# A change to a kernel

A Trainium2 kernel in raw Bass. Each change is traced through the code before it is run; then its result is given, and at the end why.

## The inputs

From the reference program:

~~~python
D_MODEL = 1024
BATCH = 1
SEQ = 256
DEPTH = 4
GRID_W = 64
CTX_LEN = 256
N_MIXERS = 3
N_A = (DEPTH + 2) // 3
N_B = (DEPTH + 1) // 3
N_C = DEPTH // 3
NORM_EPS = 1e-6
ROPE_BASE = 10000.0
Q_BLOCK = 128
NEG_INF = -1e30
MOD_GAIN = 0.5
A_HEADS = 8
A_Q_RANK = 512
A_KV_RANK = 256
A_NOPE = 128
A_ROPE = 64
A_VDIM = 128
A_WIDTH = A_HEADS * A_VDIM
A_IN = A_Q_RANK + A_KV_RANK + A_ROPE + A_WIDTH
B_HEADS = 16
B_KV_HEADS = 4
B_GROUP = B_HEADS // B_KV_HEADS
B_HDIM = 64
B_WINDOW = 128
B_BLOCK = 128
B_WIDTH = B_HEADS * B_HDIM
B_KVW = B_KV_HEADS * B_HDIM
B_IN = B_WIDTH + 2 * B_KVW + B_WIDTH
C_WIDTH = D_MODEL
C_ORDER = 2
C_SHORT = 3
C_BANDS = 16
C_EMB = 1 + 2 * C_BANDS
C_FFN = 64
C_TARGET = 1e-2
C_FAST = 0.3
C_SLOW = 1.5
C_MIN_DECAY = math.log(C_TARGET) / C_SLOW
C_MAX_DECAY = math.log(C_TARGET) / C_FAST
C_FILTER_GAIN = 0.1
C_IN = (C_ORDER + 1) * C_WIDTH + C_WIDTH
DEPTH_2 = 1
CHUNK = 64
D_POOL = D_MODEL // 2
POOL_WINDOWS = (2, 4, 8, 16)
D_MLSTM = D_MODEL // 2
def setup_inputs(seed=0):
    out = dict(first_inputs(seed))
    for name, value in second_inputs(seed + 1).items():
        if name != "x":
            out[name + "_2"] = value
    return out
def setup_inputs(seed=0):
    import zlib
    import numpy as np
    out = dict(_drawn_inputs(seed))
    spreads = {}
    factors = {'g_pre': 4.435,
     'g_post': 3.992,
     'a_g_q': 8.0,
     'a_g_kv': 3.86,
     'b_sink': 8.0,
     'c_conv_b': 3.661,
     'c_f_freq': 8.0,
     'b_rg_2': 15.549,
     'b_re_2': 41.656,
     'g_head_2': 4.256,
     'pool_scale_2': 3.17}
    for name, (base, spread) in spreads.items():
        noise = np.random.default_rng([zlib.crc32(name.encode()), seed]).standard_normal(out[name].shape)
        drawn = base * np.exp(spread * noise) if base else spread * noise
        out[name] = __import__('jax').numpy.asarray(drawn.astype(out[name].dtype))
    for name, factor in factors.items():
        out[name] = (out[name] * factor).astype(out[name].dtype)
    return out
~~~

## The kernel

This version passes the check below. Parts that the changes do not touch are left out, as marked.

~~~python
import math
from contextlib import ExitStack, contextmanager
import numpy as np
import concourse.bass as bass
# ... lines 5 to 10 stand in the diff
P = 128
D = 1024
KD = D // P
N = 256
NX = N // P
NT = 2 * NX
# ... lines 17 to 22 stand in the diff
A_H, A_QR, A_KVR, A_NOPE, A_ROPE, A_V = 8, 512, 256, 128, 64, 128
B_H, B_KVH, B_HD, B_WINDOW = 16, 4, 64, 128
# ... lines 25 to 30 left out
POOL_PAD = 16
M_H, M_HD = 4, 128
# ... lines 33 to 43 left out
    at, out = 0, {}
# ... lines 45 to 82 left out
    table, at = [], 0
    for name, _ in panel_plan():
# ... lines 85 to 95 left out
        self.sem, self.total, self.base = sem, 0, 0
    def one(self):
        self.total += 1
        return 1
# ... lines 100 to 102 left out
    def at(self, n):
        return self.base + n
class Core:
# ... lines 106 to 115 left out
    def sig(self, name):
        if name not in self.signals:
            self.signals[name] = Signal(self.stack.enter_context(self.nc.semaphore(name)))
        return self.signals[name]
# ... lines 120 to 130 left out
        before = sum(1 for j in range(i + 1) if slot_of(j) == s)
# ... lines 132 to 148 left out
    def vec(self, name, a=0, b=None):
        lo, hi = VEC[name]
        return self.vecs[:, lo + a:(hi if b is None else lo + b)]
# ... lines 152 to 172 stand in the diff
        landed = m.sig("constants_landed")
        @block.sync
        def _(sp):
            for dst, src in ((m.vecs, "vecs"), (m.cst, "cst")):
                sp.dma_start(dst[:], m.dram[src]).then_inc(landed.sem, landed.sixteen())
            sp.dma_start(m.rows[:], m.dram["rows"]).then_inc(landed.sem, landed.sixteen())
            for i in range(6 - MOD_SLOTS):
                m.issue(sp, i)
        @block.scalar
        def _(act):
            act.wait_ge(landed.sem, landed.at(16 * 3))
            nc.scalar.activation(m.cond[:], m.vec("cond"), ACT.Exp, scale=-1.0) \
                .then_inc(m.sig("act_chain").sem, m.sig("act_chain").one())
        @block.vector
        def _(dve):
            s = m.sig("dve_chain")
            dve.wait_ge(m.sig("act_chain").sem, m.sig("act_chain").at(1))
            nc.vector.memset(m.cond_wide[:], 0.0)
            after(dve, nc.vector.tensor_scalar(m.cond[:], m.cond[:], 1.0, None, ALU.add), s)
            after(dve, nc.vector.reciprocal(m.cond[:], m.cond[:]), s)
            after(dve, nc.vector.tensor_tensor(m.cond_wide[:, :, 0:2], m.cond[:].rearrange("p (s k) -> p k s", s=2),
                                               m.vec("cond").rearrange("p (s k) -> p k s", s=2), ALU.mult), s)
def enter_layer(m, layer, projection=None):
    nc, ps = m.nc, m.ps
    out_panels = m.take(2, projection, projection) if projection else []
# ... lines 198 to 201 left out
    norm = slice(NORM, NORM + NT)
    with ExitStack() as own:
        m.mod_slots = [m.sb(f"mod_slot{i}", [P, SLOT], own) for i in range(MOD_SLOTS)]
        given = m.sb("mod_given", [P, 4 * D], own)
        row = m.hT[:].rearrange("p k t -> p (k t)")[:, 0:3 * D]
        with m.step() as block:
            landed, chunk, chunk_read = m.sig("mod_given_landed"), m.sig("mod_chunk_in_psum"), m.sig("mod_chunk_read")
            cols, gates = m.sig("mod_columns_in_psum"), m.sig("mod_gate_in_psum")
# ... lines 210 to 212 left out
            def _(sp):
# ... lines 214 to 216 left out
                if projection:
# ... lines 218 to 229 left out
            def _(pe):
                if projection:
# ... lines 232 to 249 left out
                if projection:
# ... lines 251 to 255 left out
                def turn_columns(which):
# ... lines 257 to 260 left out
                    last.then_inc(cols.sem, cols.one())
                pe.wait_ge(chunk_read.sem, chunk_read.at(4))
                turn_columns(0)
                for n in range(2):
                    pe.wait_ge(chunk_read.sem, chunk_read.at(5 + n))
                    for s in range(2):
                        nc.tensor.matmul(ps[4 + 2 * s + n][:, :], m.mod_sel[:, s, :],
                                         row[:, 2 * D + n * 512:2 * D + (n + 1) * 512], start=True, stop=True) \
# ... lines 269 to 271 left out
            def _(dve):
                chain = m.sig("dve_chain")
                if projection:
                    for t in range(NT):
                        one = slice(t, t + 1)
# ... lines 277 to 284 stand in the diff
                            after(dve, nc.vector.scalar_tensor_tensor(out=y, in0=bank(t, n)[:, :], scalar=m.rstd[:, one],
# ... lines 286 to 292 left out
                def add_given(n):
# ... lines 294 to 296 left out
                    if n >= 4:
                        after(dve, add, chain)
                        add = nc.vector.tensor_tensor(part, part, given[:, 3 * D + (n - 4) * 512:3 * D + (n - 3) * 512],
                                                      ALU.mult)
                    add.then_inc(chunk_read.sem, chunk_read.one())
                dve.wait_ge(landed.sem, landed.at(16))
# ... lines 303 to 310 stand in the diff
                        j = which * KD + 4 * half
# ... lines 312 to 316 left out
                for s in range(2):
                    nc.vector.scalar_tensor_tensor(out=m.scale1[:, s, :], in0=m.scale1[:, s, :], scalar=1.0,
                                                   in1=m.vec("g_pre", layer * KD, (layer + 1) * KD),
                                                   op0=ALU.add, op1=ALU.mult)
            @block.scalar
            def _(act):
                chain = m.sig("act_chain")
                def square_x(t):
                    after(act, nc.scalar.activation(m.scratch[:, 0, :], m.x[:, t, :], ACT.Square,
                                                    accum_out=m.sums[:, NORM + t:NORM + t + 1]), chain)
                for t in range(NT):
                    if projection:
                        act.wait_ge(ready.sem, ready.at(t + 1))
                        for n in range(2):
# ... lines 331 to 337 stand in the diff
                    else:
                        act.wait_ge(tokens.sem, tokens.at(16 * NT))
                        square_x(t)
                if projection:
# ... lines 342 to 348 stand in the diff
                        nc.scalar.activation(m.gate[:, s, n * 512:(n + 1) * 512], ps[4 + 2 * s + n][:, :], ACT.Copy)
def norm_to_channels(m, tiles, out, scale, shift, by_token=None):
    nc, ps = m.nc, m.ps
    normed_at = (lambda t: m.scratch[:, t % 2, :]) if by_token is None else (lambda t: by_token[0][:, t, :])
    with m.step() as block:
# ... lines 354 to 356 left out
        def _(act):
            for t in range(tiles):
# ... lines 359 to 362 left out
                else:
                    for k in range(4, 8):
                        last = nc.scalar.activation(out[:, k, t * P:(t + 1) * P],
                                                    ps[(2 * t + 1) % 4][:, (k - 4) * P:(k - 3) * P],
                                                    ACT.Identity, scale=scale(t // NX, k),
# ... lines 368 to 370 left out
        def _(dve):
            for t in range(tiles + 1):
                if t < tiles:
                    if t >= 2:
                        dve.wait_ge(turned.sem, turned.at(2 * (t - 2) + 2))
                    if by_token is None:
                        last = nc.vector.tensor_scalar(normed_at(t), m.x[:, t, :], m.rstd[:, NORM + t:NORM + t + 1], None,
                                                       ALU.mult)
                    else:
                        last = nc.vector.scalar_tensor_tensor(out=normed_at(t), in0=m.x[:, t, :],
                                                              scalar=m.rstd[:, NORM + t:NORM + t + 1],
                                                              in1=by_token[1][:], op0=ALU.mult, op1=ALU.mult)
                    last.then_inc(normed.sem, normed.one())
                if t >= 1:
                    u = t - 1
                    dve.wait_ge(turned.sem, turned.at(2 * u + 1))
                    for k in range(4):
# ... lines 388 to 391 left out
                        elif shift is None:
                            last = nc.vector.tensor_scalar(dst, src, scale(u // NX, k), None, ALU.mult)
                        else:
                            last = nc.vector.tensor_scalar(dst, src, scale(u // NX, k), shift(u // NX, k), ALU.mult, ALU.add)
                    last.then_inc(taken[0].sem, taken[0].one())
        @block.tensor
        def _(pe):
            for t in range(tiles):
                pe.wait_ge(normed.sem, normed.at(t + 1))
                for half in range(2):
                    if t >= 2:
                        pe.wait_ge(taken[half].sem, taken[half].at(t - 1))
                    for k in range(4):
                        last = nc.tensor.transpose(ps[(2 * t + half) % 4][:, k * P:(k + 1) * P],
                                                   normed_at(t)[:, (4 * half + k) * P:(4 * half + k + 1) * P], m.ident[:, :])
                    last.then_inc(turned.sem, turned.one())
class Gates:
    def __init__(self, m, n_tok, tmp, banks=(4, 5, 6, 7)):
        self.m, self.n, self.tmp, self.banks = m, n_tok, tmp, banks
# ... lines 411 to 427 left out
        nc, chain, t = self.m.nc, self.m.sig("dve_chain"), self.tmp[:, g % 2, 0:self.n]
# ... lines 429 to 437 left out
    nc, chain = m.nc, m.sig("dve_chain")
# ... lines 439 to 449 left out
def attention(m, own, heads, streams, scale, score_parts, v_of, together=1, mask=None, sink=None):
# ... lines 451 to 460 left out
    at = lambda u, q: NX * u + q + 1
    with m.step() as block:
# ... lines 463 to 466 left out
        def _(pe):
            for step in range(U + LAG + 1):
# ... lines 469 to 495 left out
                if 0 <= u < U and u % together == together - 1:
# ... lines 497 to 500 left out
                    for kt in keys(units[u][1]):
                        for i in range(together):
                            u_i = together * w + i
                            h, s = units[u_i]
                            last = nc.tensor.matmul(ps[6 + w % 2][rows * i:rows * (i + 1), 0:N], v_of(h, kt),
                                                    probsT[:, u_i % (2 * together), kt, :],
                                                    start=kt == keys(s)[0], stop=kt == NT - 1)
                    last.then_inc(outed.sem, outed.one())
        @block.scalar
        def _(act):
            for step in range(U + LAG):
                if step < U:
# ... lines 513 to 518 left out
                    for q in range(NX):
                        bias = neg_max[:, b, q:q + 1]
                        if sink is not None:
                            nc.scalar.activation(esink[:, b, q:q + 1], sink[:, h:h + 1], ACT.Exp, bias=bias)
                        nc.scalar.activation(probs[:, b, q, first:512], scores(u, q)[:, first:512], ACT.Exp, scale=scale,
# ... lines 524 to 536 left out
        def _(dve):
            chain = m.sig("dve_chain")
            for step in range(U + LAG + 1):
                if step < U:
# ... lines 541 to 548 left out
                    if sink is None:
                        last = nc.vector.tensor_scalar(neg_max[:, b, :], neg_max[:, b, :], -scale, None, ALU.mult)
                    else:
                        last = nc.vector.tensor_scalar(neg_max[:, b, :], neg_max[:, b, :], -scale, m.neg_sink[:, h:h + 1],
# ... lines 553 to 572 left out
def project_out(m, name, tiles, gated):
# ... lines 574 to 576 left out
    norm = slice(NORM, NORM + tiles)
    with m.step() as block:
        ready, squares, added = m.sig("projected_in_psum"), m.sig("squares_summed"), m.sig("residual_added")
        @block.sync
        def _(sp):
            for i in panels:
                sp.wait_ge(ready.sem, ready.at(tiles))
                m.load_next(sp, i)
        @block.tensor
        def _(pe):
            for i in panels:
                pe.wait_ge(*m.loaded(i))
            for t in range(tiles):
                for n, i in enumerate(panels):
                    for k in range(KD):
                        last = nc.tensor.matmul(bank(t, n)[:, :], m.gT[:, k, t * P:(t + 1) * P],
                                                m.slot(i)[:, k * 512:(k + 1) * 512], start=k == 0, stop=k == KD - 1)
                last.then_inc(ready.sem, ready.one())
        @block.scalar
        def _(act):
            chain = m.sig("act_chain")
            for t in range(tiles):
                if gated:
                    act.wait_ge(ready.sem, ready.at(t + 1))
                    for n in range(2):
# ... lines 602 to 614 stand in the diff
            for t in range(tiles):
                one = slice(t, t + 1)
                if gated:
# ... lines 618 to 625 stand in the diff
                    part = m.x[:, t, n * 512:(n + 1) * 512]
                    if gated:
                        y = m.scratch[:, 1, n * 512:(n + 1) * 512]
                        after(dve, nc.vector.scalar_tensor_tensor(out=y, in0=bank(t, n)[:, :], scalar=m.rstd[:, one],
# ... lines 630 to 633 left out
                        last = nc.vector.tensor_tensor(part, part, bank(t, n)[:, :], ALU.add)
                    if n == 0:
# ... lines 636 to 643 stand in the diff
    streams = 2 if layer < DEPTH - 1 else 1
# ... lines 645 to 647 left out
    with ExitStack() as own:
# ... lines 649 to 652 left out
        with ExitStack() as early:
            cq = m.sb("cq", [P, NT, A_QR], early)
# ... lines 655 to 665 left out
def latent_inputs(m, layer, streams, cq, ckv, kr2, cqT, ckvT, krT):
# ... lines 667 to 669 left out
    cols = NT + tq
    panels = m.take(4, f"a_cq{layer}", f"a_ckv{layer}", f"a_gate{layer}", f"a_gate{layer}")
    TURN_AFTER = 3
    with m.step() as block:
# ... lines 674 to 677 left out
        width = (A_QR, A_KVR + A_ROPE)
        @block.sync
        def _(sp):
            for n in range(2):
                sp.wait_ge(ready.sem, ready.at(tq + n * NT))
                m.load_next(sp, panels[n])
            for n in range(2):
                sp.wait_ge(gates.ready.sem, gates.ready.at(4 * n + 4))
                m.load_next(sp, panels[2 + n])
        @block.tensor
        def _(pe):
# ... lines 689 to 698 left out
            for g in range(8):
# ... lines 700 to 704 left out
                if 0 <= t < NT:
# ... lines 706 to 714 left out
                    if t < tq:
                        for c in range(4):
                            last = nc.tensor.transpose(b[:, c * P:(c + 1) * P], cq[:, t, c * P:(c + 1) * P], m.ident[:, :])
                    last.then_inc(turned.sem, turned.one())
        @block.scalar
        def _(act):
            for g, (kind, t) in enumerate(groups):
                act.wait_ge(ready.sem, ready.at(g + 1))
                src, c = ps[g % 4], (t + NT if kind == 0 else t)
                nc.scalar.activation((cq if kind == 0 else ckv)[:, t, :], src[:, 0:width[kind]], ACT.Copy)
                w = A_QR if kind == 0 else A_KVR
# ... lines 726 to 732 stand in the diff
                if 0 <= t < NT:
                    act.wait_ge(turned.sem, turned.at(t + 1))
                    a, b, tok = ps[2 * (t % 2)], ps[2 * (t % 2) + 1], slice(t * P, (t + 1) * P)
                    for c in range(2):
                        nc.scalar.activation(ckvT[:, c, tok], a[:, c * P:(c + 1) * P], ACT.Copy,
                                             scale=m.vec("a_g_kv", 2 * j + c, 2 * j + c + 1))
# ... lines 739 to 741 left out
                    if t < tq:
                        for c in range(4):
                            last = nc.scalar.activation(cqT[:, c, tok], b[:, c * P:(c + 1) * P], ACT.Copy,
                                                        scale=m.vec("a_g_q", 4 * j + c, 4 * j + c + 1))
                    last.then_inc(turned_read.sem, turned_read.one())
        @block.vector
        def _(dve):
            chain = m.sig("dve_chain")
            nc.vector.memset(krT[64:P, 0, :], 0.0)
# ... lines 751 to 758 stand in the diff
                    lat = ckv[:, t, 0:A_KVR]
                    kr = ckv[:, t, A_KVR:].rearrange("p (h x c) -> p h x c", h=1, x=2)
                    nc.vector.tensor_scalar(lat, lat, m.rstd[:, t:t + 1], None, ALU.mult)
# ... lines 762 to 767 left out
                    if t < tq:
                        after(dve, last, chain)
                        last = nc.vector.tensor_scalar(cq[:, t, :], cq[:, t, :], m.rstd[:, NT + t:NT + t + 1], None, ALU.mult)
# ... lines 771 to 782 left out
        def _(sp):
            for n, count in enumerate((tq, 2 * tq, 2 * tq + 2 * NT)):
                sp.wait_ge(d_ready.sem, d_ready.at(count))
                m.load_next(sp, panels[n])
# ... lines 787 to 836 left out
        def _(act):
            for a in range(2 * A_H):
                act.wait_ge(a_ready.sem, a_ready.at(a + 1))
                if a < A_H:
                    last = nc.scalar.activation(qnT[:, a, 0:tq * P], ps[a % 4][:, 0:tq * P], ACT.Copy)
                else:
                    last = nc.scalar.activation(knT[:, a - A_H, :], ps[a % 4][:, :], ACT.Copy)
                last.then_inc(a_read.sem, a_read.one())
# ... lines 845 to 896 left out
        def _(sp):
            sp.dma_start(mask[:], m.dram["band"]).then_inc(landed.sem, landed.sixteen())
            for n in range(3):
                sp.wait_ge(ready.sem, ready.at((n + 1) * NT))
                m.load_next(sp, panels[n])
            for n in range(2):
                sp.wait_ge(gates.ready.sem, gates.ready.at(4 * n + 4))
                m.load_next(sp, panels[3 + n])
            sp.wait_ge(landed.sem, landed.at(16))
# ... lines 906 to 923 left out
        def _(act):
            for g in range(8):
                gates.exponential(act, g)
# ... lines 927 to 955 left out
        def _(pe):
            for g, (c, t) in enumerate(groups):
                if g >= 4:
                    pe.wait_ge(read.sem, read.at(g - 3))
                for b in range(4):
                    src = q[:, t, c * 512 + b * P:c * 512 + (b + 1) * P] if c < 2 else \
                        k2[:, t, b].rearrange("p a c -> p (a c)")
                    last = nc.tensor.transpose(ps[g % 4][:, b * P:(b + 1) * P], src, m.ident[:, :])
                last.then_inc(turned.sem, turned.one())
        @block.scalar
        def _(act):
            for g, (c, t) in enumerate(groups):
                act.wait_ge(turned.sem, turned.at(g + 1))
                src = ps[g % 4][:, :].rearrange("p (b t) -> p b t", b=4)
                if c < 2:
                    last = nc.scalar.activation(qT[:, 4 * c:4 * c + 4, t * P:(t + 1) * P], src, ACT.Copy)
                else:
                    for odd in range(2):
                        rows = slice(64 * odd, 64 * odd + 64)
                        last = nc.scalar.activation(kT[rows, odd, :, t * P:(t + 1) * P], src[rows], ACT.Copy)
                last.then_inc(read.sem, read.one())
        @block.vector
        def _(dve):
            nc.vector.memset(kT[64:P, 0], 0.0)
            nc.vector.memset(kT[0:64, 1], 0.0)
# ... lines 981 to 1018 left out
        v, chain, h, rows = self.m.nc.vector, self.m.sig("dve_chain"), self.h[i], self.rows[i]
# ... lines 1020 to 1049 left out
        def _(sp):
            filter_units.load(sp)
            for n in range(6):
                sp.wait_ge(ready.sem, ready.at(4 * n + 4))
                m.load_next(sp, panels[n])
            for n in range(2):
                sp.wait_ge(gates.ready.sem, gates.ready.at(4 * n + 4))
                m.load_next(sp, panels[6 + n])
            sp.wait_ge(filter_units.landed.sem, filter_units.landed.at(64))
# ... lines 1059 to 1150 left out
class Filters:
# ... lines 1152 to 1165 left out
    def pair(self, dve, r, t, order, half):
        v, both, cols = self.m.nc.vector, self.both, slice(half * 512, (half + 1) * 512)
# ... lines 1168 to 1174 left out
def conv_rounds(m, own, filters, dft, idft, kdft, u):
# ... lines 1176 to 1187 left out
    with m.step() as block:
# ... lines 1189 to 1191 left out
        gated, folded = m.sig("convolved_gated"), m.sig("convolved_folded")
        cols = lambda half: slice(half * 512, (half + 1) * 512)
# ... lines 1194 to 1235 left out
        def _(dve):
            chain = m.sig("dve_chain")
            def take(r, s):
# ... lines 1239 to 1247 left out
                nc.vector.tensor_tensor(gate if order == 0 else here, here, gate, ALU.mult).then_inc(gated.sem, gated.one())
# ... lines 1249 to 1267 left out
            dve.wait_ge(gated.sem, gated.at(2 * R))
        @block.gpsimd
        def _(pool):
            for r, (order, half) in enumerate(rounds):
# ... lines 1272 to 1279 left out
                if order == 0:
                    for s in range(2):
                        first, second = (u[:, 2 * s + t, 1, cols(half)] for t in range(2))
                        pool.wait_ge(gated.sem, gated.at(2 * r + s + 1))
# ... lines 1284 to 1300 left out
        def _(sp):
            sp.wait_ge(filters.ready.sem, filters.ready.at(NX * R))
            m.load_next(sp, filters.w3)
            sp.wait_ge(made.sem, made.at(NX * R))
            m.load_next(sp, filters.decay)
# ... lines 1306 to 1311 left out
        def _(pe):
            for g, (t, c) in enumerate(groups):
                if g >= 4:
                    pe.wait_ge(read.sem, read.at(g - 3))
                for b in range(4):
                    k = 4 * c + b
                    last = nc.tensor.transpose(ps[g % 4][:, b * P:(b + 1) * P], u[:, t, 0, k * P:(k + 1) * P], m.ident[:, :])
                last.then_inc(turned.sem, turned.one())
        @block.vector
        def _(dve):
            for g, (t, c) in enumerate(groups):
                dve.wait_ge(turned.sem, turned.at(g + 1))
                dst = m.gT[:, 4 * c:4 * c + 4, t * P:(t + 1) * P]
                back = ps[g % 4][:, :].rearrange("p (b t) -> p b t", b=4)
                nc.vector.tensor_tensor(dst, back[:, :, ::-1] if t % 2 else back, dst, ALU.mult) \
                    .then_inc(read.sem, read.one())
# ... lines 1328 to 1351 left out
def second_inputs(m, own, go, up, qk, qkT, v, zif, tri, causal, counts, poolT, fcum, rbc):
# ... lines 1353 to 1355 left out
    with ExitStack() as mine, m.step() as block:
        sums = [m.sb(f"window{i}", [P, POOL_PAD + N], mine) for i in range(2)]
# ... lines 1358 to 1360 left out
        tmp = m.sb("log_tmp", [P, NX, M_H], mine)
# ... lines 1362 to 1374 left out
        def _(sp):
            for dst, src in ((tri, "tri"), (counts, "counts"), (causal, "causal")):
                sp.dma_start(dst[:], m.dram[src]).then_inc(landed.sem, landed.sixteen())
            for n in range(4):
                sp.wait_ge(ready.sem, ready.at(done_at(n)))
                m.load_next(sp, panels[n])
            sp.wait_ge(gates.ready.sem, gates.ready.at(4))
            m.load_next(sp, panels[4])
            sp.wait_ge(pooled.sem, pooled.at(4))
            m.load_next(sp, panels[5])
# ... lines 1385 to 1432 left out
        def _(act):
            for g, (n, j) in enumerate(groups):
# ... lines 1435 to 1444 left out
                if (n, j) == ("if", NX - 1):
                    act.wait_ge(biased.sem, biased.at(1))
                    after(act, nc.scalar.activation(tmp[:], tmp[:], ACT.Exp), m.sig("act_chain"))
                    nc.scalar.activation(tmp[:], tmp[:], ACT.Ln, bias=1.0).then_inc(softened.sem, softened.one())
            act.wait_ge(conved.sem, conved.at(2 * M_H))
            nc.scalar.activation(expo[:], qkT[:], ACT.Exp, scale=-1.0).then_inc(expd.sem, expd.one())
# ... lines 1451 to 1456 left out
        def _(dve):
# ... lines 1458 to 1464 left out
            nc.vector.tensor_tensor(tmp[:], tmp[:], f_pre, ALU.min).then_inc(biased.sem, biased.one())
            dve.wait_ge(softened.sem, softened.at(1))
            after(dve, nc.vector.tensor_scalar(lf[:], f_pre, 0.0, None, ALU.min), chain)
            nc.vector.tensor_tensor(lf[:], lf[:], tmp[:], ALU.subtract).then_inc(summed.sem, summed.one())
            dve.wait_ge(cum.sem, cum.at(1))
            after(dve, nc.vector.tensor_copy(fcum[:].rearrange("p t h -> p (t h)"), ps[4][:, 0:NX * M_H]), chain)
            nc.vector.tensor_tensor(tmp[:], i_pre, fcum[:], ALU.subtract).then_inc(rin.sem, rin.one())
# ... lines 1472 to 1485 left out
            nc.vector.tensor_copy(rT[:], ps[5][0:M_H, 0:N]).then_inc(rcopied.sem, rcopied.one())
# ... lines 1487 to 1507 left out
def mlstm_heads(m, own, qkT, v, causal, fcum, rbc, go, hmT, ga, gb, poolT):
# ... lines 1509 to 1514 left out
    with ExitStack() as mine, m.step() as block:
# ... lines 1516 to 1518 left out
        cols = m.sb("mlstm_cols", [P, 2, 8], mine)
        hm = m.sb("h_mlstm", [P, NX, M_H, M_HD], mine)
        stats = m.sb("head_stats", [P, 3, NX * M_H], mine)
# ... lines 1522 to 1530 left out
        def _(sp):
            for n in range(4):
                sp.wait_ge(gates.ready.sem, gates.ready.at(4 * n + 4))
                m.load_next(sp, panels[n])
            sp.wait_ge(branch.sem, branch.at(KD))
            m.load_next(sp, panels[4])
        @block.tensor
        def _(pe):
# ... lines 1539 to 1543 left out
            for step in range(U + 1):
                if step < U:
# ... lines 1546 to 1549 left out
                    nc.tensor.matmul(ps[u % 2][:, 0:N], qkT[:, h, t * P:(t + 1) * P], qkT[:, M_H + h, :], start=True, stop=True) \
                        .then_inc(scored.sem, scored.one())
                    gate_products(u)
                if step >= 1:
# ... lines 1554 to 1565 left out
                    for s in range(NX):
                        last = nc.tensor.matmul(ps[4 + u % 2][:, 0:M_HD], swT[:, u % 2, s, :], v[:, s, h * M_HD:(h + 1) * M_HD],
# ... lines 1568 to 1570 left out
            for c in range(KD):
                for k in range(4):
                    last = nc.tensor.matmul(ps[c // 2][:, c % 2 * N:(c % 2 + 1) * N],
                                            m.slot(panels[4])[:, k * D + c * P:k * D + (c + 1) * P],
# ... lines 1575 to 1578 left out
            for h in range(M_H):
                if h >= 2:
                    pe.wait_ge(finished.sem, finished.at(h - 1))
                for t in range(NX):
                    last = nc.tensor.transpose(ps[6 + h % 2][:, t * P:(t + 1) * P], hm[:, t, h, :], m.ident[:, :])
                last.then_inc(back.sem, back.one())
        @block.scalar
        def _(act):
            def take_head(u):
                t, h = units[u]
                act.wait_ge(outed.sem, outed.at(u + 1))
                nc.scalar.activation(hm[:, t, h, :], ps[4 + u % 2][:, 0:M_HD], ACT.Copy).then_inc(taken.sem, taken.one())
            for step in range(U + 1):
                if step < U:
                    u = step
                    act.wait_ge(argued.sem, argued.at(u + 1))
                    nc.scalar.activation(col(u, STAB), col(u, STAB), ACT.Exp, scale=-1.0)
                    if u >= 2:
                        act.wait_ge(turned.sem, turned.at(u - 1))
                    nc.scalar.activation(weight[:, u % 2, :], masked[:, u % 2, :], ACT.Exp, bias=col(u, NEG)) \
# ... lines 1599 to 1606 left out
                    nc.scalar.activation(swT[:, u % 2].rearrange("p s t -> p (s t)"), ps[2 + u % 2][:, 0:N], ACT.Copy) \
                        .then_inc(copied.sem, copied.one())
# ... lines 1609 to 1616 stand in the diff
            for step in range(U + 1):
                if step < U:
# ... lines 1619 to 1627 left out
                if 1 <= step <= U:
# ... lines 1629 to 1632 left out
                    after(dve, nc.vector.scalar_tensor_tensor(out=w, in0=ps[u % 2][:, 0:N], scalar=M_HD ** -0.5, in1=w,
# ... lines 1634 to 1645 left out
            n = NX * M_H
            mean, var, rstd = stats[:, 0, :], stats[:, 1, :], stats[:, 2, :]
            wide = [P, n, M_HD]
            sq = m.scratch[:].rearrange("p a b -> p (a b)")[:, 0:n * M_HD].rearrange("p (n c) -> p n c", n=n)
            after(dve, nc.vector.tensor_reduce(mean, all_h, AX, ALU.add), chain)
            after(dve, nc.vector.tensor_scalar(mean, mean, 1.0 / M_HD, None, ALU.mult), chain)
# ... lines 1652 to 1659 stand in the diff
                dve.wait_ge(back.sem, back.at(h + 1))
                nc.vector.scalar_tensor_tensor(out=hmT[:, h, :], in0=ps[6 + h % 2][:, 0:N], scalar=m.vec("g_head", h, h + 1),
                                               in1=go[:, h, :], op0=ALU.mult, op1=ALU.mult).then_inc(finished.sem, finished.one())
def second_merge(m, hmT, ga, gb):
    nc, ps = m.nc, m.ps
    (panel,) = m.take(1, "s_br_b")
    with m.step() as block:
        ready, used = m.sig("branch_in_psum"), m.sig("branch_used")
        @block.sync
        def _(sp):
            sp.wait_ge(ready.sem, ready.at(KD))
            m.load_next(sp, panel)
        @block.tensor
        def _(pe):
            pe.wait_ge(*m.loaded(panel))
            for c in range(KD):
                if c >= 4:
                    pe.wait_ge(used.sem, used.at(c - 3))
                for k in range(4):
                    last = nc.tensor.matmul(ps[4 + c % 4][:, 0:N], m.slot(panel)[:, k * D + c * P:k * D + (c + 1) * P],
                                            hmT[:, k, :], start=k == 0, stop=k == 3)
                last.then_inc(ready.sem, ready.one())
        @block.vector
        def _(dve):
            chain = m.sig("dve_chain")
# ... lines 1685 to 1693 left out
def route(m, own, h):
# ... lines 1695 to 1697 left out
    m.longest = m.sb("longest_list", [P, 1], own, dt=mybir.dt.int32)
    with ExitStack() as mine:
        g_row = m.sb("g_ffn", [P, D], mine)
# ... lines 1701 to 1703 left out
            def _(sp):
                sp.dma_start(g_row[:], m.dram["g_ffn"]).then_inc(landed.sem, landed.sixteen())
                for i in range(N_DENSE + RING, N_DENSE + MOE_RING):
                    m.issue(sp, i)
                sp.wait_ge(landed.sem, landed.at(16))
        norm_to_channels(m, NX, m.hT, None, None, by_token=(h, g_row))
    w_route = m.vec("w_route").rearrange("p (k c) -> p k c", k=KD)
    with ExitStack() as mine, m.step() as block:
# ... lines 1712 to 1728 left out
        def _(sp):
            sp.dma_start(tri[:], m.dram["tri"]).then_inc(landed.sem, landed.sixteen())
# ... lines 1731 to 1747 left out
        def _(act):
            act.wait_ge(argued.sem, argued.at(1))
            nc.scalar.activation(onehot[:], glog[:], ACT.Exp)
            nc.scalar.activation(c[:, :, 1:2], c[:, :, 0:1], ACT.Exp).then_inc(expd.sem, expd.one())
# ... lines 1752 to 1807 left out
def expert_lists(m, own, h):
# ... lines 1809 to 1820 left out
    with m.step() as block:
# ... lines 1822 to 1910 left out
        def _(act):
# ... lines 1912 to 1917 left out
            def body(pair, more):
                act.wait_ge(mid.sem, pair * 2 + mid.base + 1)
                nc.scalar.activation(hid[:], ps[6][:, :], ACT.Exp, scale=-1.0).then_inc(expd.sem, 1)
# ... lines 1921 to 1974 left out
def expert_overflow(m, own):
# ... lines 1976 to 1985 left out
    with m.step() as block:
# ... lines 1987 to 1993 left out
        def _(sp):
            with sp.If(overflows(sp)):
                sp.dma_start(sel, m.dram["selector"]).then_inc(landed, 16)
                def load(e):
                    for s in range(3):
                        sp.dma_start(m.slots[s][:], m.dram["panels"][bass.ds(e * 3 + N_DENSE + s, 1)]
                                     .rearrange("o p c -> (o p) c")).then_inc(loaded, 16)
                load(0)
                with sp.Fori(1, N_EXP) as e:
                    sp.wait_ge(downed, e)
                    load(e)
# ... lines 2005 to 2042 left out
        def _(act):
            with act.If(overflows(act)):
                for e in range(N_EXP):
                    act.wait_ge(wide, e + 1)
                    nc.scalar.activation(spread[:, e, :], ps[4 + e % 4][:, 0:N], ACT.Copy).then_inc(taken, 1)
                with act.Fori(0, N_EXP) as e:
                    for c in range(4):
                        act.wait_ge(mid, e * 4 + c + 1)
                        nc.scalar.activation(ex[:, c % 2, :], bank(0, c), ACT.Exp, scale=-1.0).then_inc(expd, 1)
        @block.vector
        def _(dve):
            with dve.If(overflows(dve)):
                nc.vector.memset(zero[:], 0.0).then_inc(chain, 1)
                nc.vector.tensor_scalar(left[:], m.place[:], float(SLOTS), None, ALU.is_ge).then_inc(chain, 1)
# ... lines 2057 to 2081 left out
def finish(m):
    nc = m.nc
    with m.step() as block:
        g_final = m.sb("g_final", [P, D])
# ... lines 2086 to 2088 left out
        def _(act):
            for t in range(NX):
# ... lines 2091 to 2102 stand in the diff
                                               in1=g_final[:],
                                               op0=ALU.mult, op1=ALU.mult).then_inc(done.sem, done.one())
        @block.sync
        def _(sp):
            sp.dma_start(g_final[:], m.dram["g_final"]).then_inc(landed.sem, landed.sixteen())
            for t in range(NX):
                sp.wait_ge(done.sem, done.at(t + 1))
                sp.dma_start(m.dram["out"][0, t * P:(t + 1) * P, :], m.scratch[:, t, :]).then_inc(stored.sem, stored.sixteen())
            sp.wait_ge(stored.sem, stored.at(16 * NX))
def build(nc, dram):
    with ExitStack() as stack:
# ... lines 2114 to 2117 left out
        m.x = m.sb("x_tok", [P, NT, D])
        m.hT = m.sb("hT", [P, KD, 512])
        m.scratch = m.sb("scratch", [P, 2, D])
        m.gate = m.sb("gate_rows_all", [P, 2, D])
# ... lines 2122 to 2126 left out
        m.sums, m.var, m.rstd, m.tmp = (m.sb(n, [P, NORM + NT]) for n in ("sums", "var", "rstd", "tmp8"))
# ... lines 2128 to 2154 left out
def k_major(w, cols=None):
# ... lines 2156 to 2178 left out
    at = half + 0.5
# ... lines 2180 to 2203 left out
def lay_out(i):
# ... lines 2205 to 2238 left out
    cols = [n * 512 for n in range(5)] + [at_if + 8 + n * 512 for n in range(4)]
# ... lines 2240 to 2285 left out
~~~

## The check

Each version is built for the chip and then run in the instruction-level simulator with its race detector on. The run must end, and the outputs must be finite and agree with the reference within bounds. A version can fail by a data race, a semaphore race, a deadlock, NaN or inf, wrong values, a read of memory that it has not written, or a refusal by the build. The simulator fills memory that was never written with NaN and refuses most reads of bytes that still belong to an earlier tile. The race detector takes semaphore waits and drains, with what follows from them, as order. Queue order serves between TensorE's matmuls and transposes, except in the row-tile case below; on another engine it does not order a compute instruction's write after an earlier compute instruction's read, whatever the distance. It also counts as data races, when nothing orders them, two engines on one PSUM bank and 32-partition quadrant, reads included; two matmuls from different row tiles of one tiling mode into one bank and quadrant; and two Pool instructions in which different Q7 cores both read or both write the same 16 partitions, the cores being counted from each operand's start partition. A wait on an engine's compute instruction covers its earlier compute instructions. Most reads of SBUF or PSUM bytes last written under another tensor's name are refused, padding included.

## Change 1, to the kernel above

~~~diff
--- before.py
+++ after.py
@@ -5,6 +5,7 @@
 from concourse import mybir
 F32 = mybir.dt.float32
 U32 = mybir.dt.uint32
+I32 = mybir.dt.int32
 ALU = mybir.AluOpType
 ACT = mybir.ActivationFunctionType
 AX = mybir.AxisListType.X
@@ -17,6 +18,8 @@
 DEPTH = 4
 EPS = 1e-6
 NORM = 2 * NT
+ROOT_SEED = float(0x5F3759DF - 2 ** 22 - 2 ** 31)
+ROOT_STEPS = 3
 GRID_W = 64
 ROPE_BASE = 10000.0
 MASKED = -1e30
@@ -152,21 +155,16 @@
 def after(eng, ins, signal):
     ins.then_inc(signal.sem, signal.one())
     eng.wait_ge(signal.sem, signal.total)
-def variance(m, dve, v, sums, inv_n):
-    m.nc.vector.tensor_scalar(v, sums, inv_n, EPS, ALU.mult, ALU.add) \
-        .then_inc(m.sig("variance_ready").sem, m.sig("variance_ready").one())
-def rough_rstd(m, act, v, y, nth=1):
-    s, rough = m.sig("act_chain"), m.sig("rough_rstd_ready")
-    act.wait_ge(m.sig("variance_ready").sem, m.sig("variance_ready").at(nth))
-    after(act, m.nc.scalar.activation(y, v, ACT.Ln), s)
-    m.nc.scalar.activation(y, y, ACT.Exp, scale=-0.5).then_inc(rough.sem, rough.one())
-def fine_rstd(m, dve, v, y, tmp, nth=1):
-    s = m.sig("dve_chain")
-    dve.wait_ge(m.sig("rough_rstd_ready").sem, m.sig("rough_rstd_ready").at(nth))
-    after(dve, m.nc.vector.tensor_tensor(tmp, y, y, ALU.mult), s)
-    after(dve, m.nc.vector.tensor_tensor(tmp, tmp, v, ALU.mult), s)
-    after(dve, m.nc.vector.tensor_scalar(tmp, tmp, -0.5, 1.5, ALU.mult, ALU.add), s)
-    after(dve, m.nc.vector.tensor_tensor(y, y, tmp, ALU.mult), s)
+def inverse_root(m, dve, sums, inv_n, v, y, tmp):
+    chain, vec = m.sig("dve_chain"), m.nc.vector
+    bits = y.bitcast(I32)
+    after(dve, vec.tensor_scalar(v, sums, 0.5 * inv_n, 0.5 * EPS, ALU.mult, ALU.add), chain)
+    after(dve, vec.tensor_scalar(bits, v.bitcast(I32), 1, None, ALU.arith_shift_right), chain)
+    after(dve, vec.tensor_scalar(bits, bits, -1.0, ROOT_SEED, ALU.mult, ALU.add), chain)
+    for _ in range(ROOT_STEPS):
+        after(dve, vec.tensor_tensor(tmp, y, y, ALU.mult), chain)
+        after(dve, vec.tensor_tensor(tmp, tmp, v, ALU.mult), chain)
+        after(dve, vec.scalar_tensor_tensor(out=y, in0=tmp, scalar=-1.5, in1=y, op0=ALU.add, op1=ALU.mult), chain)
 def load_constants(m):
     nc = m.nc
     with m.step() as block:
@@ -277,8 +275,7 @@
                         dve.wait_ge(squares.sem, squares.at(t + 1))
                         after(dve, nc.vector.tensor_tensor(m.sums[:, one], m.sums[:, one], m.sums[:, NT + t:NT + t + 1],
                                                            ALU.add), chain)
-                        variance(m, dve, m.var[:, one], m.sums[:, one], 1.0 / D)
-                        fine_rstd(m, dve, m.var[:, one], m.rstd[:, one], m.tmp[:, one], t + 1)
+                        inverse_root(m, dve, m.sums[:, one], 1.0 / D, m.var[:, one], m.rstd[:, one], m.tmp[:, one])
                         for n in range(2):
                             part = m.x[:, t, n * 512:(n + 1) * 512]
                             y = m.scratch[:, 1, n * 512:(n + 1) * 512]
@@ -303,8 +300,7 @@
                 for n in range(6):
                     add_given(n)
                 dve.wait_ge(squares.sem, squares.at(NT + 1 if projection else 1))
-                variance(m, dve, m.var[:, norm], m.sums[:, norm], 1.0 / D)
-                fine_rstd(m, dve, m.var[:, norm], m.rstd[:, norm], m.tmp[:, norm], NT + 1 if projection else 1)
+                inverse_root(m, dve, m.sums[:, norm], 1.0 / D, m.var[:, norm], m.rstd[:, norm], m.tmp[:, norm])
                 for which in range(2):
                     dve.wait_ge(cols.sem, cols.at(which + 1))
                     for half in range(2):
@@ -331,7 +327,6 @@
                             after(act, nc.scalar.activation(m.scratch[:, 0, 0:512], bank(t, n)[:, :], ACT.Square,
                                                             accum_out=m.sums[:, n * NT + t:n * NT + t + 1]), chain)
                         nc.scalar.nop().then_inc(squares.sem, squares.one())
-                        rough_rstd(m, act, m.var[:, t:t + 1], m.rstd[:, t:t + 1], t + 1)
                         if t >= 1:
                             act.wait_ge(added.sem, added.at(t))
                             square_x(t - 1)
@@ -342,7 +337,6 @@
                     act.wait_ge(added.sem, added.at(NT))
                     square_x(NT - 1)
                 nc.scalar.nop().then_inc(squares.sem, squares.one())
-                rough_rstd(m, act, m.var[:, norm], m.rstd[:, norm], NT + 1 if projection else 1)
                 for n in range(2):
                     for s in range(2):
                         act.wait_ge(gates.sem, gates.at(2 * n + s + 1))
@@ -602,13 +596,11 @@
                         after(act, nc.scalar.activation(m.scratch[:, 0, 0:512], bank(t, n)[:, :], ACT.Square,
                                                         accum_out=m.sums[:, n * NT + t:n * NT + t + 1]), chain)
                     nc.scalar.nop().then_inc(squares.sem, squares.one())
-                    rough_rstd(m, act, m.var[:, t:t + 1], m.rstd[:, t:t + 1], t + 1)
             for t in range(tiles):
                 act.wait_ge(added.sem, added.at(t + 1))
                 after(act, nc.scalar.activation(m.scratch[:, 0, :], m.x[:, t, :], ACT.Square,
                                                 accum_out=m.sums[:, NORM + t:NORM + t + 1]), chain)
             nc.scalar.nop().then_inc(squares.sem, squares.one())
-            rough_rstd(m, act, m.var[:, norm], m.rstd[:, norm], tiles + 1 if gated else 1)
         @block.vector
         def _(dve):
             chain = m.sig("dve_chain")
@@ -618,8 +610,7 @@
                     dve.wait_ge(squares.sem, squares.at(t + 1))
                     after(dve, nc.vector.tensor_tensor(m.sums[:, one], m.sums[:, one], m.sums[:, NT + t:NT + t + 1],
                                                        ALU.add), chain)
-                    variance(m, dve, m.var[:, one], m.sums[:, one], 1.0 / D)
-                    fine_rstd(m, dve, m.var[:, one], m.rstd[:, one], m.tmp[:, one], t + 1)
+                    inverse_root(m, dve, m.sums[:, one], 1.0 / D, m.var[:, one], m.rstd[:, one], m.tmp[:, one])
                 else:
                     dve.wait_ge(ready.sem, ready.at(t + 1))
                 for n in range(2):
@@ -636,8 +627,7 @@
                         after(dve, last, chain)
                 last.then_inc(added.sem, added.one())
             dve.wait_ge(squares.sem, squares.at(tiles + 1 if gated else 1))
-            variance(m, dve, m.var[:, norm], m.sums[:, norm], 1.0 / D)
-            fine_rstd(m, dve, m.var[:, norm], m.rstd[:, norm], m.tmp[:, norm], tiles + 1 if gated else 1)
+            inverse_root(m, dve, m.sums[:, norm], 1.0 / D, m.var[:, norm], m.rstd[:, norm], m.tmp[:, norm])
 def latent_layer(m, layer):
     nc, ps = m.nc, m.ps
     j = layer // 3
@@ -726,7 +716,6 @@
                 after(act, nc.scalar.activation(m.scratch[:, 0, 0:w], src[:, 0:w], ACT.Square, accum_out=m.sums[:, c:c + 1]),
                       m.sig("act_chain"))
                 nc.scalar.nop().then_inc(read.sem, read.one())
-            rough_rstd(m, act, m.var[:, 0:cols], m.rstd[:, 0:cols])
             for g in range(8):
                 gates.exponential(act, g)
                 t = g - TURN_AFTER
@@ -751,8 +740,7 @@
             nc.vector.memset(krT[0:64, 1, :], 0.0)
             dve.wait_ge(read.sem, read.at(len(groups)))
             after(dve, nc.vector.tensor_scalar(m.sums[:, 0:NT], m.sums[:, 0:NT], A_QR / A_KVR, None, ALU.mult), chain)
-            variance(m, dve, m.var[:, 0:cols], m.sums[:, 0:cols], 1.0 / A_QR)
-            fine_rstd(m, dve, m.var[:, 0:cols], m.rstd[:, 0:cols], m.tmp[:, 0:cols])
+            inverse_root(m, dve, m.sums[:, 0:cols], 1.0 / A_QR, m.var[:, 0:cols], m.rstd[:, 0:cols], m.tmp[:, 0:cols])
             for g in range(8):
                 if g < NT:
                     t = g
@@ -1609,8 +1597,6 @@
                 if step >= 2:
                     take_head(step - 2)
             take_head(U - 1)
-            n = NX * M_H
-            rough_rstd(m, act, stats[:, 1, 0:n], stats[:, 2, 0:n])
         @block.vector
         def _(dve):
             chain = m.sig("dve_chain")
@@ -1652,8 +1638,7 @@
             after(dve, nc.vector.tensor_tensor(all_h, all_h, mean.unsqueeze(2).broadcast_to(wide), ALU.subtract), chain)
             after(dve, nc.vector.tensor_tensor(sq, all_h, all_h, ALU.mult), chain)
             after(dve, nc.vector.tensor_reduce(var, sq, AX, ALU.add), chain)
-            variance(m, dve, var, var, 1.0 / M_HD)
-            fine_rstd(m, dve, var, rstd, m.tmp[:, 0:n])
+            inverse_root(m, dve, var, 1.0 / M_HD, var, rstd, m.tmp[:, 0:n])
             after(dve, nc.vector.tensor_tensor(all_h, all_h, rstd.unsqueeze(2).broadcast_to(wide), ALU.mult), chain)
             nc.vector.nop().then_inc(centred.sem, centred.one())
             for h in range(M_H):
@@ -2091,12 +2076,10 @@
                 after(act, nc.scalar.activation(m.scratch[:, t, :], m.x[:, t, :], ACT.Square,
                                                 accum_out=m.sums[:, t:t + 1]), m.sig("act_chain"))
             nc.scalar.nop().then_inc(squares.sem, squares.one())
-            rough_rstd(m, act, m.var[:, 0:NX], m.rstd[:, 0:NX])
         @block.vector
         def _(dve):
             dve.wait_ge(squares.sem, squares.at(1))
-            variance(m, dve, m.var[:, 0:NX], m.sums[:, 0:NX], 1.0 / D)
-            fine_rstd(m, dve, m.var[:, 0:NX], m.rstd[:, 0:NX], m.tmp[:, 0:NX])
+            inverse_root(m, dve, m.sums[:, 0:NX], 1.0 / D, m.var[:, 0:NX], m.rstd[:, 0:NX], m.tmp[:, 0:NX])
             dve.wait_ge(landed.sem, landed.at(16))
             for t in range(NX):
                 nc.vector.scalar_tensor_tensor(out=m.scratch[:, t, :], in0=m.x[:, t, :], scalar=m.rstd[:, t:t + 1],
~~~

### Trace

1. The diff, hunk by hunk.
 - It adds `I32`, `ROOT_SEED` and `ROOT_STEPS = 3`.
 - `variance`, `rough_rstd` and `fine_rstd` go. `inverse_root` replaces them, all on VectorE, through `dve_chain`. The semaphores `variance_ready` and `rough_rstd_ready` lose their users.
 - `enter_layer`: two VectorE calls, on columns `t:t+1` and 8:12 of sums/var/rstd/tmp8. Two ScalarE calls are removed.
 - `project_out`: the same pair, on columns `t` and 8:8+tiles.
 - `latent_inputs`: one call on columns 0:cols, and one ScalarE call removed.
 - `mlstm_heads`: one call on `stats` rows 1 and 2 with 8 columns, and `rough_rstd` plus its `n` removed from ScalarE.
 - `finish`: one call on columns 0:2, and one ScalarE call removed.

2. Does any wait survive its removed increment? The diff removes `variance` calls 2+2+1+1+1 = 7, `fine_rstd` 7 and `rough_rstd` 7. ScalarE's wait on `variance_ready` and VectorE's wait on `rough_rstd_ready` were inside the deleted functions. `n = NX * M_H` is still defined in the vector block for `m.tmp[:, 0:n]`, and ScalarE's only printed use of it went with the call. The printed code has no orphaned wait.

3. Arithmetic of the seed. 0x5F3759DF = 1597463007. Less 2^22 that is 1593268703; less 2^31 it is -554214945. The first instruction gives v = 0.5·(mean+eps). Take a mean of 1: v = 0.5, bits 0x3F000000, shifted to 0x1F800000 = 528482304. Negated and added, the result is -1082697249, which is the pattern 0xBF7759DF, or y = -0.966. The target is 1/sqrt(1) = 1, so the magnitude is the usual seed and the sign is negative. Is a negative start wrong? One step computes `(tmp + -1.5) * y` = -(1.5 - v·y²)·y, which flips the sign. Three steps from a negative start run positive, negative, positive. `ROOT_STEPS = 3` is odd, so the final y is positive.

4. Precision of the integer step. The Trainium skill's VectorE page says integers are exact only below 2^24, because the ALU is fp32. The shifted bits (5·10^8) round to a multiple of 32 and the sum (1.08·10^9) to a multiple of 128. A pattern error near 100 units against a 2^23 mantissa is about 1e-5 relative, tiny beside the seed's 3.4%. Newton errors go 3.4e-2, about 1.7e-3, about 4.5e-6, then the fp32 floor. Small end: sums = 0 gives v = 5e-7, y near 1000, exponent ordinary. Large end: even bits>>1 near 1.07e9 gives about -1.62e9, above -2^31. No int32 overflow follows.

5. Is the shift legal, and is its immediate right? `tensor_scalar(bits, v.bitcast(I32), 1, None, ALU.arith_shift_right)` has int32 in and out in SBUF. The skill's operand page says raw-bit immediates are raw patterns and lists an arithmetic right shift that saturates at 31. If integer 1 were encoded as 1.0, the shift would saturate and y would start near -9e18 and diverge. The code passes a Python integer here and floats (`-1.0`, `ROOT_SEED`) in the arithmetic instruction, so each immediate suits its mode. How the builder encodes it is not printed; this remains the main uncertainty. v is positive, so the arithmetic shift brings in zero. The bits are an fp32 view of the same tensor name, at the same 4-byte width, so no foreign bytes are read.

6. Chaining. Each of the 3 + 9 = 12 instructions goes through `after`, which increments `dve_chain` and waits for its total. v is written and waited for before the shift; bits is written and waited for before being updated in place; tmp and y likewise. In `mlstm_heads` sums and v are both `var`: an elementwise in-place instruction, safe. First read of y as float comes after both integer writes. The count on `dve_chain` grows from 4 to 12 per call, and `after` uses the running total, so its waits follow.

7. What ordering did the removed ScalarE waits supply? `project_out`, gated, tiles 0 and 1: ScalarE formerly stopped after tile 0 until VectorE had made its variance. Now it may square tile 1 while VectorE works on tile 0. ScalarE writes `sums` columns 1 and NT+1 = 5; VectorE touches 0 and 4. ScalarE uses `scratch[:, 0, 0:512]`, VectorE `scratch[:, 1, ...]`. TensorE fills all tiles without waiting for a reader, so the passing code needs distinct banks per (t, n); ScalarE on tile 1 and VectorE on tile 0 then differ in bank. On one tile VectorE waits `squares.at(t + 1)`, whose nop follows a ScalarE completion wait.

8. The later loop of `project_out` writes `sums` 8:8+tiles after `added.at(t + 1)` and only increments `squares` again at the end. VectorE reads 8:8+tiles after `squares.at(tiles + 1 if gated else 1)`. That is closed.

9. `enter_layer`: could ScalarE now overwrite `m.gate` too early? Formerly it waited for the norm variance, after `add_given(5)`. Now it waits on `gates.at(1)`. That matmul waits `chunk_read.at(5)`, which VectorE reaches only after every projection tile, so reads of the old gate rows there have finished. For n=1, `chunk_read.at(6)` applies. The banks ScalarE reads are `ps[4 + 2 * s + n]`, just written by those matmuls; a VectorE read still open there would already collide with the TensorE write. The bank lines of the chunks and columns are left out.

10. `square_x(t - 1)` waits `added.at(t)`, so x is final; it writes scratch row 0 and column 8+t-1, which VectorE reads only after `squares.at(NT + 1)`. Without projection, `squares.at(1)` is the sole nop. Both hold.

11. `latent_inputs`: ScalarE now enters `gates.exponential(act, 0)` without the variance wait. Its last square has completed through `after`, so a shared scratch is free on its own side. VectorE waits `read.at(len(groups))` before using sums and normalizing ckv/cq, and ScalarE's later copies wait `turned`. The `krT` memsets touch 64:P of half 0 and 0:64 of half 1; ScalarE's writes to krT and the interior of Gates are left out. Scaling: ckv sums ×2, then 1/512, equals 1/256.

12. `mlstm_heads`: the removed call was ScalarE's last work. m.tmp has NORM+NT = 12 columns and 8 are used. `centred` is incremented by a nop after a completed wait. `finish`: VectorE overwrites `scratch[:, t, :]` only after `squares.at(1)`, following both ScalarE squares.

13. Who wrote rstd before, and does VectorE's new first write race an older reader? The printed readers in earlier steps, such as `norm_to_channels`, lie behind the `m.step()` edge. Inside a step, each rstd column is written once before its readers. The body of `m.step` is not printed, though var was already rewritten by VectorE at the same places.

14. Weighing: no ordering fault or numerical fault was found, and the new root is at least as accurate as the table exponential. The riskiest new access is the int32 view of y and v with the shift immediate; `after` orders it, and the integer 1 with int32 operands makes it meaningful. The residual risk is a builder rule on that shift, or an unseen user of a removed ordering. The forecast is a pass.

Verdict before the run: it passes the check (chance of passing: 85 in 100).

### Result

The version passed the check.

## Why change 1 passed

A near version was refused by the build:

~~~text
AssertionError: tensor_scalar on nc.gpsimd: op0=pow and op1=bypass must each be one of bypass, add, subtract, mult, max, min, is_equal, is_gt, is_ge, is_le, is_lt, the Pool engine's TENSOR_SCALAR op set (neuron-cc: NCC_IXCG966 "Instruction engine check failed (Pool)"; a bit-vector op pair is a Vector-engine-only form there, NCC_IBIR766). not_equal and the bit-vector ops run on nc.vector.tensor_scalar; divide, pow, mod and abs_max on neither engine's tensor_scalar
  line 2153, in build: enter_layer(m, layer, outs[layer - 1] if layer else None)
  line 320, in enter_layer: @block.gpsimd
  line 325, in _: rough_rstd(m, pool, m.var[:, norm], m.rstd[:, norm], NT + 1 if projection else 1)
[cut]
~~~

From that version to this one (the hunks that bear on the fault; 12 others are left out):

~~~diff
--- before.py
+++ after.py
@@ -18,4 +19,6 @@
 EPS = 1e-6
 NORM = 2 * NT
+ROOT_SEED = float(0x5F3759DF - 2 ** 22 - 2 ** 31)
+ROOT_STEPS = 3
 GRID_W = 64
 ROPE_BASE = 10000.0
@@ -153,18 +156,14 @@
     ins.then_inc(signal.sem, signal.one())
     eng.wait_ge(signal.sem, signal.total)
-def variance(m, dve, v, sums, inv_n):
-    m.nc.vector.tensor_scalar(v, sums, inv_n, EPS, ALU.mult, ALU.add) \
-        .then_inc(m.sig("variance_ready").sem, m.sig("variance_ready").one())
-def rough_rstd(m, pool, v, y, nth=1):
-    rough = m.sig("rough_rstd_ready")
-    pool.wait_ge(m.sig("variance_ready").sem, m.sig("variance_ready").at(nth))
-    m.nc.gpsimd.tensor_scalar(y, v, -0.5, None, ALU.pow).then_inc(rough.sem, rough.one())
-def fine_rstd(m, dve, v, y, tmp, nth=1):
-    s = m.sig("dve_chain")
-    dve.wait_ge(m.sig("rough_rstd_ready").sem, m.sig("rough_rstd_ready").at(nth))
-    after(dve, m.nc.vector.tensor_tensor(tmp, y, y, ALU.mult), s)
-    after(dve, m.nc.vector.tensor_tensor(tmp, tmp, v, ALU.mult), s)
-    after(dve, m.nc.vector.tensor_scalar(tmp, tmp, -0.5, 1.5, ALU.mult, ALU.add), s)
-    after(dve, m.nc.vector.tensor_tensor(y, y, tmp, ALU.mult), s)
+def inverse_root(m, dve, sums, inv_n, v, y, tmp):
+    chain, vec = m.sig("dve_chain"), m.nc.vector
+    bits = y.bitcast(I32)
+    after(dve, vec.tensor_scalar(v, sums, 0.5 * inv_n, 0.5 * EPS, ALU.mult, ALU.add), chain)
+    after(dve, vec.tensor_scalar(bits, v.bitcast(I32), 1, None, ALU.arith_shift_right), chain)
+    after(dve, vec.tensor_scalar(bits, bits, -1.0, ROOT_SEED, ALU.mult, ALU.add), chain)
+    for _ in range(ROOT_STEPS):
+        after(dve, vec.tensor_tensor(tmp, y, y, ALU.mult), chain)
+        after(dve, vec.tensor_tensor(tmp, tmp, v, ALU.mult), chain)
+        after(dve, vec.scalar_tensor_tensor(out=y, in0=tmp, scalar=-1.5, in1=y, op0=ALU.add, op1=ALU.mult), chain)
 def load_constants(m):
     nc = m.nc
@@ -318,10 +315,4 @@
                                                    in1=m.vec("g_pre", layer * KD, (layer + 1) * KD),
                                                    op0=ALU.add, op1=ALU.mult)
-            @block.gpsimd
-            def _(pool):
-                if projection:
-                    for t in range(NT):
-                        rough_rstd(m, pool, m.var[:, t:t + 1], m.rstd[:, t:t + 1], t + 1)
-                rough_rstd(m, pool, m.var[:, norm], m.rstd[:, norm], NT + 1 if projection else 1)
             @block.scalar
             def _(act):
~~~

The root is easiest to break at its seed, where one instruction needs raw bits and the next needs arithmetic. `tensor_scalar(bits, v.bitcast(I32), 1, None, ALU.arith_shift_right)` runs on VectorE with an integer immediate and int32 operands. The following line uses float immediates `-1.0` and `ROOT_SEED`, whose offset of 2^31 makes the seed negative. Each round multiplies by `tmp - 1.5`, which flips the sign, so `ROOT_STEPS = 3` ends positive. Rounding above 2^24 costs about 1e-5, which the Newton rounds remove. `after` orders all twelve instructions, and the removed waits went together with their increments.

The near version computed the root with `m.nc.gpsimd.tensor_scalar(y, v, -0.5, None, ALU.pow)`. The build refused it at the `rough_rstd` call in the `@block.gpsimd` of `enter_layer`: `op0=pow` is outside Pool's TENSOR_SCALAR set, and the message adds that pow is on "neither engine's tensor_scalar". Moving that line to VectorE would therefore be refused too, by the message (not run). This version has no pow. Its shift is a bit-vector op, which the message places on `nc.vector.tensor_scalar`. The deciding rule, the op set per engine, comes from the message.

The trace in hindsight. The forecast was right. Steps 3 and 5 decided it: the negative seed with an odd number of rounds, and the legality and immediate of the shift. Recounted: -554214945, -1082697249 and its pattern 0xBF7759DF, the errors 3.4e-2, 1.7e-3 and 4.5e-6, seven removed calls of each kind, and 4 against 12 chained instructions all hold. Two statements are wrong in wording, without effect on the verdict: step 5 calls the bits an fp32 view, while `y.bitcast(I32)` is an int32 view of an fp32 tensor, and step 13 says that each rstd column is written once, while one `inverse_root` call writes it five times, all before its readers. The result settles step 5's open doubt for the builder and simulator; behaviour on the chip was not run. Step 9 leaned on left-out chunk and column banks, step 11 on the inside of `gates.exponential` and ScalarE's unseen krT writes, and step 13 on the unprinted body of `m.step`.

To carry over. When a root or power moves from ScalarE to another engine, check each ALU op against that engine's op set, then check that immediates match the raw-bit or arithmetic mode and that the seed's sign agrees with the number of sign-flipping rounds.
